# A change to a kernel

A Trainium2 kernel in raw Bass. Each change is traced through the code before it is run; then its result is given, and at the end why.

## The inputs

From the reference program:

~~~python
D_MODEL = 1024
BATCH = 1
SEQ = 1024
DEPTH = 1
NORM_EPS = 1e-6
GLA_HEADS = 4
GLA_DK = 64
GLA_DV = 128
GLA_GATE_RANK = 16
GLA_GATE_TEMP = 16.0
GLA_CHUNK = 64
GLA_KW = GLA_HEADS * GLA_DK
GLA_VW = GLA_HEADS * GLA_DV
HGRN_HEADS = 4
HGRN_DIM = 128
HGRN_CHUNK = 64
HGRN_W = HGRN_HEADS * HGRN_DIM
SSM_D_INNER = D_MODEL
SSM_HEAD_DIM = 64
SSM_HEADS = SSM_D_INNER // SSM_HEAD_DIM
SSM_GROUPS = 4
SSM_STATE = 128
SSM_CONV = 4
SSM_CHUNK = 128
SSM_CONV_DIM = SSM_D_INNER + 2 * SSM_GROUPS * SSM_STATE
N_BRANCHES = 3
MOE_GROUPS = 4
MOE_EXPERTS_PER_GROUP = 8
MOE_EXPERTS = MOE_GROUPS * MOE_EXPERTS_PER_GROUP
MOE_TOP_K = 2
MOE_FF = 512
MOE_BLOCK = 128
IN_SPLITS = (GLA_KW, GLA_KW, GLA_VW, GLA_GATE_RANK, GLA_VW,
             HGRN_W, HGRN_W, HGRN_W, HGRN_W,
             SSM_D_INNER, SSM_CONV_DIM, SSM_HEADS,
             N_BRANCHES * D_MODEL)
kernel_name = "hybrid_gla_hgrn2_ssd_hmoe"
~~~

The reference program's inputs, by name, type and shape:

~~~text
x: float32 [1, 1024, 1024]
norm1_w: float32 [1, 1024]
w_in: float32 [1, 1024, 9760]
gla_gk_up: float32 [1, 16, 256]
gla_gk_bias: float32 [1, 256]
gla_norm_w: float32 [1, 512]
hgrn_lb_logits: float32 [1, 512]
hgrn_norm_w: float32 [1, 512]
ssm_conv_w: float32 [1, 4, 2048]
ssm_conv_b: float32 [1, 2048]
ssm_dt_bias: float32 [1, 16]
ssm_a_log: float32 [1, 16]
ssm_d: float32 [1, 16]
ssm_norm_w: float32 [1, 1024]
w_br_gla: float32 [1, 512, 1024]
w_br_hgrn: float32 [1, 512, 1024]
w_br_ssm: float32 [1, 1024, 1024]
w_out: float32 [1, 1024, 1024]
norm2_w: float32 [1, 1024]
router_group_w: float32 [1, 1024, 4]
router_group_b: float32 [1, 4]
router_expert_w: float32 [1, 1024, 32]
router_expert_b: float32 [1, 32]
moe_w_gate: float32 [1, 32, 1024, 512]
moe_w_up: float32 [1, 32, 1024, 512]
moe_w_down: float32 [1, 32, 512, 1024]
final_norm_w: float32 [1024]
~~~

## The kernel

This version passes the check below. Parts that the changes do not touch are left out, as marked.

~~~python
import math
from contextlib import ExitStack
import numpy as np
import concourse.bass as bass
from concourse import mybir
F32 = mybir.dt.float32
F32R = mybir.dt.float32r
I32 = mybir.dt.int32
U32 = mybir.dt.uint32
U8 = mybir.dt.uint8
ALU = mybir.AluOpType
ACT = mybir.ActivationFunctionType
# ... lines 13 to 16 left out
CH = 128
# ... lines 18 to 65 left out
def norm1_and_decays(nc, io, dr, ident, h_hi, h_lo, w_raw, w_hi, w_lo, x_n, qk_stored):
# ... lines 67 to 73 left out
    with ExitStack() as ctx:
        sb = lambda name, shape, dt=F32: ctx.enter_context(nc.sbuf_tensor(name, shape, dt))
# ... lines 76 to 142 left out
        def _(sp):
# ... lines 144 to 183 left out
        def _(pool):
# ... lines 185 to 216 left out
        def _(act):
# ... lines 218 to 259 left out
        def _(dve):
# ... lines 261 to 308 left out
            def to_abs(q):
# ... lines 310 to 313 left out
                if q == 0:
                    own.link(nc.vector.tensor_copy(glow[:], acc[0][0:GLA_RANK, :]))
                    r = slice(DT, DT + 16)
                    nc.vector.tensor_scalar(xs[b][r, :], acc[0][r, :], dt_bias[r, :], None, ALU.add).then_inc(acc_free, 1)
                    dve.wait_ge(acc_free, 1)
                else:
                    r = slice(0, P)
# ... lines 321 to 328 left out
            for q in range(N_CHAIN):
# ... lines 330 to 337 left out
                if q == 0:
                    r = slice(DT, DT + 16)
# ... lines 340 to 353 left out
        def _(pe):
# ... lines 355 to 363 left out
            def half_tile(q, half, hi, lo):
                hs = slice(half * 512, half * 512 + 512)
                for k in range(KT):
                    if half == 0 and (q, k) in TURNS:
                        turn(TURNS[q, k])
                    for w, h in ((hi, h_hi), (hi, h_lo), (lo, h_hi)):
                        ins = nc.tensor.matmul(acc[q][:, hs], w[:, k, :], h[:, k, hs], start=k == 0 and w is hi and h is h_hi,
                                               stop=k == KT - 1 and w is lo, skip_group_check=True)
                if half:
                    ins.then_inc(mm_done, 1)
            def tile(q, hi, lo):
                for k in range(KT):
                    for w, h in ((hi, h_hi), (hi, h_lo), (lo, h_hi)):
                        for half in range(2):
                            hs = slice(half * 512, half * 512 + 512)
                            ins = nc.tensor.matmul(acc[q % 3][:, hs], w[:, k, :], h[:, k, hs],
                                                   start=k == 0 and w is hi and h is h_hi,
                                                   stop=k == KT - 1 and w is lo, skip_group_check=True)
# ... lines 382 to 385 left out
            for half in range(2):
                pe.wait_ge(h_ready, NCH // 2 * (half + 1))
                for q in range(FIRST):
                    if half == 0 and q < 2:
                        pe.wait_ge((v_split, w_split)[q], 1)
                    ws = slice((q - 1) * P, q * P)
                    half_tile(q, half, *((v_hi, v_lo) if q == 0 else (w_hi[0][:, :, ws], w_lo[0][:, :, ws])))
            def pair(i, q):
                pe.wait_ge(w_split, i + 1)
                for a in range(2):
# ... lines 396 to 399 left out
                    ws = slice(a * P, (a + 1) * P)
# ... lines 401 to 403 left out
            for g in range(GK_T):
                q = 1 + HF_T + g
                pe.wait_ge(acc_free, q - 2)
                for half in range(2):
                    hs = slice(half * 512, half * 512 + 512)
# ... lines 409 to 413 left out
def project(nc, io, dr, h_hi, h_lo, w_raw, w_hi, w_lo, l_raw, l_hi, l_lo, qk_stored, stored):
# ... lines 415 to 422 left out
    assert len(HEAD) + sum(n for _, n, _, _ in LOOPS) == 2 * PROJECT_STORES
    with ExitStack() as ctx:
        sb = lambda name, shape, dt=F32: ctx.enter_context(nc.sbuf_tensor(name, shape, dt))
# ... lines 426 to 457 left out
        def _(sp):
# ... lines 459 to 470 left out
        def _(pool):
# ... lines 472 to 488 left out
        def _(act):
# ... lines 490 to 518 left out
        def _(dve):
# ... lines 520 to 523 left out
            pairs, t0 = [(n, sum(m for _, m, _, _ in LOOPS[:q])) for q, (_, n, kind, _) in enumerate(LOOPS) if kind == "conv"][0]
# ... lines 525 to 544 left out
        def _(pe):
# ... lines 546 to 577 left out
def mixers(nc, io, dr, ident, h_hi, h_lo, l_raw, l_hi, l_lo, stored):
    LEVELS = [64 >> n for n in range(7)]
    NL = len(LEVELS)
    NE = NL + 1
    NS = NL + 2
    CT = 6
    QT = 8
    NH = GLA_HEADS + HG_HEADS
    N_PAR = 5
    HALF = P // 2
    GH = SSM_HEADS // SSM_GROUPS
    LAST = NCH - 1
    with ExitStack() as ctx:
        sb = lambda name, shape, dt=F32: ctx.enter_context(nc.sbuf_tensor(name, shape, dt))
        sem = semaphores(nc, ctx, stored)
        many = lambda n, name, shape, dt=F32: [sb(f"{name}{b}", shape, dt) for b in range(n)]
        q_in, k_in, b_in = many(2, "q_in", [P, QT, CH]), many(2, "k_in", [P, CT, CH]), many(2, "b_in", [P, CT, CH])
# ... lines 595 to 605 left out
        k_lv, q_lv = many(2, "k_lv", [P, CT * CH]), many(2, "q_lv", [P, QT * HALF])
# ... lines 607 to 613 left out
        mask_f = sb("mask_f", [P, HALF])
        mask = many(NL, "mask", [P, NH * HALF], U8)
# ... lines 616 to 620 left out
        psum = ctx.enter_context(nc.psum_tensor("psum", [P, 8, 512], F32))
        two = lambda n: psum[:, n:n + 2, :].rearrange("p a b -> p (a b)")
        sc_ps = [psum[:, 0, :], psum[:, 1, :]]
# ... lines 624 to 705 left out
        def _(sp):
# ... lines 707 to 710 left out
            def load_qk(c):
                b = c % 2
                sp.dma_start(k_in[b][:, 0:2, :], tiles(dr["qk"][256:512], c)).then_inc(qk_loaded[b], 16)
                sp.dma_start(k_in[b][:, 2:6, :], tiles(dr["k_hg"], c)).then_inc(qk_loaded[b], 16)
                gq = tiles(dr["qk"][0:256], c)
                for a in range(2):
                    r = slice(a * HALF, (a + 1) * HALF)
                    sp.dma_start(q_in[b][r, 2 * a:2 * a + 2, :], gq[r]).then_inc(qk_loaded[b], 16)
                sp.dma_start(q_in[b][:, 4:8, :], tiles(dr["silu_a"][512:1024], c)).then_inc(qk_loaded[b], 16)
# ... lines 720 to 730 left out
            def load_eb(c):
                for a in range(2):
                    sp.dma_start(eb_in[a * HALF:(a + 1) * HALF, :, :],
                                 dr["b_ssm"][a::2, c * CH:(c + 1) * CH].unsqueeze(0).to_broadcast([HALF, 8, CH])).then_inc(eb_loaded, 16)
# ... lines 735 to 752 left out
            for a in range(2):
                sp.dma_start(d_col[a * HALF:(a + 1) * HALF, :], io["ssm_d"][a::2].unsqueeze(0).to_broadcast([HALF, 8]))\
# ... lines 755 to 786 left out
        def _(pool):
            for b in range(2):
                nc.gpsimd.memset(q_in[b][:, 0:4, :], 0.0).then_inc(q_zeroed, 1)
            n = 0
            for lv, h in enumerate(LEVELS):
                nb = CH // (2 * h)
                if lv:
                    pool.wait_ge(mask_ready, lv)
# ... lines 795 to 812 left out
        def _(act):
# ... lines 814 to 835 left out
            def relative(c, lv):
                i, h = NE * c + lv, LEVELS[lv]
# ... lines 838 to 856 left out
            def body(c):
# ... lines 858 to 870 left out
                def differences(heads):
                    for h in heads:
# ... lines 873 to 895 left out
                nc.scalar.copy(flat(k_in[b][:]), mid_ps[:, 0:CT * P]).then_inc(kT_ready, 1)
# ... lines 897 to 929 left out
        def _(dve):
# ... lines 931 to 943 left out
            for b in range(2):
                own.link(nc.vector.memset(k_lv[b][:], 0.0))
            for lv in range(NL):
                dve.wait_ge(mask_sem, 3 * lv + 3)
                nc.vector.tensor_copy(mask[lv][:].rearrange("p (a h) -> p a h", h=HALF),
                                      mask_f[:].unsqueeze(1).to_broadcast([P, NH, HALF])).then_inc(mask_ready, 1)
# ... lines 950 to 953 left out
            def intra_in(c, s):
                dve.wait_ge(intra_ready, 2 * c + s + 1)
                ks = slice(4 * s, 4 * s + 4)
# ... lines 957 to 966 left out
            def dec(i):
                c, lv = divmod(i, NE)
# ... lines 969 to 971 left out
                if lv == 0:
# ... lines 973 to 976 left out
                if lv < NL:
                    h = LEVELS[lv]
# ... lines 979 to 1005 left out
            def body(c):
                b, h0 = c % 2, PREFIX + PER_CHUNK * c
                def factors(lv):
                    h, e = LEVELS[lv], ex[(NE * c + lv) % 3]
                    dve.wait_ge(e_ready, NE * c + lv + 1)
                    v = lambda x: x.rearrange("p (n w) -> p n w", w=2 * h)
                    k6 = v(flat(k_in[b][:]))
                    q8 = q_in[b][:].rearrange("p a (n w) -> p a n w", w=2 * h)
                    e6 = e[:].rearrange("p (a n w) -> p a n w", a=CT, w=2 * h)
                    ql = q_lv[lv % 2][:].rearrange("p (a n h) -> p a n h", a=QT, h=h)
                    tt(v(k_lv[lv % 2][:])[:, :, 0:h], k6[:, :, 0:h], v(e[:])[:, :, 0:h], ALU.mult)
                    tt(ql[:, 0:2], q8[:, 0:2, :, h:2 * h], e6[:, 0:2, :, h:2 * h], ALU.mult)
                    tt(ql[:, 2:8], q8[:, 2:8, :, h:2 * h], e6[:, :, :, h:2 * h], ALU.mult).then_inc(qk_ready, 1)
                def diagonal_in(a):
# ... lines 1020 to 1024 left out
                    nc.vector.copy_predicated(score[:, a * 512:(a + 1) * 512], mask_d[:], sc_ps[a]).then_inc(score_ready, 1)
                def scores_in(lv):
                    n, h = NS * c + 2 + lv, LEVELS[lv]
# ... lines 1028 to 1031 left out
                    nc.vector.copy_predicated(score[:].rearrange("p (n w) -> p n w", w=2 * h)[:, :, h:2 * h],
                                              v(mask[lv][:]), v(sc_ps[lv % 2])).then_inc(score_ready, 1)
# ... lines 1034 to 1073 left out
                factors(5)
                late(h0 + 1)
                scores_in(4)
                factors(6)
                dve.wait_ge(xT_ready, c + 1)
                tt(xdt[:], mid_ps.rearrange("p (h e) -> p h e", e=SSM_HD),
                   tok[:, c, 1, :].unsqueeze(2).to_broadcast([P, SSM_HEADS, SSM_HD]), ALU.mult).then_inc(xdt_ready, 1)
                scores_in(5)
                dec(i0 + 8)
                dve.wait_ge(e_ready, NE * c + NE)
                dve.wait_ge(qk_ready, NE * c + NL)
                tt(k_in[b][:], k_in[b][:], ex[(NE * c + NL) % 3][:].rearrange("p (a t) -> p a t", t=CH), ALU.mult).then_inc(qk_ready, 1)
                dve.wait_ge(eb6_ready, c + 1)
                tt(q_in[b][:, 0:2, :], q_in[b][:, 0:2, :], b_in[b][:, 0:2, :], ALU.mult)
                tt(q_in[b][:, 2:8, :], q_in[b][:, 2:8, :], b_in[b][:], ALU.mult).then_inc(q_dec_ready, 1)
                scores_in(6)
                dve.wait_ge(wexp_ready, c + 1)
                dve.wait_ge(cbm_ready, c + 1)
                w4 = wmat[:].rearrange("p (g r) t -> p g r t", r=GH)
                tt(w4, w4, cbm[:].unsqueeze(2).to_broadcast([P, SSM_GROUPS, GH, CH]), ALU.mult).then_inc(w_ready, 1)
                if c:
                    ssm_out(c - 1)
                dec(i0 + 9)
                dec(i0 + 10)
                late(h0 + 2)
                dve.wait_ge(small_ready, c + 1)
                dve.wait_ge(inter_ready, c + 1)
                if c:
                    dve.wait_ge(yb_ready, c)
                tt(yt[:], inter_ps.rearrange("p (k t) -> p k t", t=CH), eb_in[:], ALU.mult).then_inc(inter_used, 1)
                late(h0 + 3)
                dve.wait_ge(upd_ready, c + 1)
                own.link(tt(state[:], state[:], b_in[b][:, :, CH - 1:CH].to_broadcast([P, CT, P]), ALU.mult))
                tt(state[:], state[:], mid_ps[:, 0:CT * P].rearrange("p (a e) -> p a e", e=P), ALU.add).then_inc(state_ready, 1)
                dve.wait_ge(inter_used, c + 1)
                intra_in(c, 0)
            project_stored(dve)
            for i in range(3):
                dec(i)
            late(1)
            for c in range(NCH):
                if c == 1:
                    dve.wait_ge(par_in, 16 * N_PAR)
                body(c)
            intra_in(LAST, 1)
            x_in_sum(LAST)
            z_gated(LAST)
            gla_hgrn_out(LAST)
            for h in range(PREFIX + PER_CHUNK * NCH - 1, LATE_H):
                late(h)
            ssm_out(LAST)
        @block.tensor
        def _(pe):
            at = [0]
            def fill(n):
                for _ in range(n):
                    h, i = divmod(at[0], LATE_MM)
                    at[0] += 1
                    t, half, k, q = h // 2, h % 2, i // 3, i % 3
                    bank = late_bank(h)
                    if i == 0:
                        if t >= 2:
                            pe.wait_ge(l_split, t - 1)
                        before = [g for g in range(h) if late_bank(g) == bank]
                        if before:
                            pe.wait_ge(l_evicted, before[-1] + 1)
                        if bank == 0:
                            pe.wait_ge(inter_used, NCH)
                    w, x = ((l_hi, h_hi), (l_hi, h_lo), (l_lo, h_hi))[q]
                    ins = nc.tensor.matmul(psum[:, bank, :], w[t % 2][:, k, :], x[:, k, half * 512:half * 512 + 512],
                                           start=i == 0, stop=i == LATE_MM - 1, skip_group_check=True)
                    if i == LATE_MM - 1:
                        ins.then_inc(l_done, 1)
            SLOT = LATE_MM // 3
            def heads():
                for h in range(GLA_HEADS):
                    yield h, h // 2 + 2 * (h % 2), h // 2, slice(HALF * (h % 2), HALF * (h % 2) + HALF)
                for h in range(HG_HEADS):
                    yield GLA_HEADS + h, 4 + h, 2 + h, slice(0, P)
            def level(c, lv):
# ... lines 1154 to 1163 stand in the diff
                pe.wait_ge(qk_loaded[b], 80 * turns(c))
# ... lines 1165 to 1174 stand in the diff
                pe.wait_ge(o_used, c + 1)
                for g in range(SSM_GROUPS):
                    ins = nc.tensor.matmul(o_ps[:, g * 256:(g + 1) * 256], bT[:, g, :], xdt[:, g * GH:(g + 1) * GH, :], start=True, stop=True)
                ins.then_inc(hupd_ready, 1)
            def ssm_means(c):
                pe.wait_ge(sq2_ready, c + 1)
                pe.wait_ge(ms_read, c + 1)
                s2 = yb.rearrange("p (g a) t -> p a g t", a=2)
                for a in range(2):
                    ins = nc.tensor.matmul(mid_ps[:, 0:512], mean_b[:], s2[:, a], start=a == 0, stop=a == 1)
                ins.then_inc(ms2_ready, 1)
            def intra(c, s):
                if s == 0:
                    pe.wait_ge(w_ready, c + 1)
                    pe.wait_ge(bT_ready, c + 1)
                else:
                    pe.wait_ge(intra_used, 2 * c + 1)
                for h in range(s * 8, s * 8 + 8):
                    r = slice(HALF * (h % 2), HALF * (h % 2) + HALF)
                    k = h // 2 - 4 * s
                    ins = nc.tensor.matmul(ssm_ps[r, k * CH:(k + 1) * CH], xdt[:, h, :], wmat[:, h, :], start=True, stop=True,
                                           skip_group_check=True)
                ins.then_inc(intra_ready, 1)
            def body(c):
                b = c % 2
                diagonal(c)
                if c:
                    intra(c - 1, 1)
                fill(SLOT)
                level(c, 0)
                fill(SLOT)
                level(c, 1)
                fill(SLOT)
                level(c, 2)
                pe.wait_ge(bc_loaded, 16 * (c + 1))
                if c:
                    pe.wait_ge(intra_used, 2 * c)
                else:
                    pe.wait_ge(tok_ready, 1)
                for g in range(SSM_GROUPS):
                    ins = nc.tensor.matmul(ssm_ps[:, g * CH:(g + 1) * CH], bc_in[:, g, :], bc_in[:, 4 + g, :], start=True, stop=True)
                ins.then_inc(cb_ready, 1)
                fill(SLOT)
                level(c, 3)
                if c:
                    ssm_state(c - 1)
                fill(SLOT)
                if c:
                    ssm_means(c - 1)
                pe.wait_ge(cbm_ready, c + 1)
                for g in range(SSM_GROUPS):
                    ins = nc.tensor.transpose(ssm_ps[:, g * P:(g + 1) * P], bc_in[:, g, :], ident[:])
                ins.then_inc(bT_ps_ready, 1)
                fill(SLOT)
                level(c, 4)
                fill(SLOT)
                pe.wait_ge(x_loaded, 16 * (c + 1))
                if c:
                    pe.wait_ge(ms2_read, c)
                for k in range(8):
                    ins = nc.tensor.transpose(mid_ps[:, k * P:(k + 1) * P], x_in[:, k, :], ident[:])
                ins.then_inc(xT_ready, 1)
                fill(SLOT)
                level(c, 5)
                fill(SLOT)
                level(c, 6)
                fill(2 * SLOT)
                pe.wait_ge(qk_ready, NE * c + NE)
                pe.wait_ge(xdt_ready, c + 1)
                for a in range(CT):
                    ins = nc.tensor.transpose(mid_ps[:, a * P:(a + 1) * P], k_in[b][:, a, :], ident[:])
                ins.then_inc(kT_ps_ready, 1)
                fill(SLOT)
                pe.wait_ge(v_loaded, 16 * (c + 1))
                pe.wait_ge(q_dec_ready, c + 1)
                pe.wait_ge(score_ready, NS * c + NS)
                if c:
                    pe.wait_ge(state_ready, c)
                    pe.wait_ge(hst_ready, c)
                for h, qa, a, r in heads():
                    nc.tensor.matmul(o_ps[:, h * CH:(h + 1) * CH], v_in[:, h, :], score[:, h * CH:(h + 1) * CH], start=True, stop=False)
                    ins = nc.tensor.matmul(o_ps[:, h * CH:(h + 1) * CH], state[:, a, :], q_in[b][:, qa, :], start=False, stop=True)
# ... lines 1257 to 1264 left out
                for h, qa, a, r in heads():
                    ins = nc.tensor.matmul(mid_ps[r, a * P:(a + 1) * P], k_in[b][:, a, r], v_in[:, h, :], start=True, stop=True,
                                           skip_group_check=True)
# ... lines 1268 to 1301 left out
def merge_and_route(nc, io, dr, ident, w_raw, y_raw, recs, recs_in):
# ... lines 1303 to 1319 left out
    with ExitStack() as ctx:
        sb = lambda name, shape, dt=F32: ctx.enter_context(nc.sbuf_tensor(name, shape, dt))
# ... lines 1322 to 1350 left out
        psum = ctx.enter_context(nc.psum_tensor("mpsum", [P, 8, 512], F32))
# ... lines 1352 to 1425 left out
        def _(sp):
# ... lines 1427 to 1517 left out
        def _(pool):
# ... lines 1519 to 1550 left out
        def _(act):
# ... lines 1552 to 1651 left out
        def _(dve):
# ... lines 1653 to 1663 left out
            def rest_y(p):
                dve.wait_ge(y_hi_ready, p + 1)
                q = p % PIECES
                ks = slice(q * PK, (q + 1) * PK)
# ... lines 1668 to 1731 left out
            def places(i):
# ... lines 1733 to 1743 left out
                for pick, (o1, ix, r, w) in enumerate(((oh1, i1, r1, w1), (oh2, i2, r2, w2))):
                    cs = slice(c0, c0 + n)
# ... lines 1746 to 1831 left out
        def _(pe):
# ... lines 1833 to 1886 left out
            def out_piece(p):
# ... lines 1888 to 1890 left out
                for c in OUT0:
                    if p == 0 and c != HC - 1:
                        pe.wait_ge(merged_ready, DM - 1 if c == 0 else DM)
                    for k in (2 * p, 2 * p + 1):
                        pe.wait_ge(merged_ready, k + 1)
                        for q, (m, w) in enumerate(((m_hi, hi), (m_hi, lo), (m_lo, hi))):
                            for half in range(2):
                                at = (k - 2 * p) * D + half * 512
                                ins = nc.tensor.matmul(psum[:, out_bank(c) + half, :], m[:, k, c * CH:(c + 1) * CH], w[:, at:at + 512],
                                                       start=k == 0 and q == 0, stop=k == KT - 1 and q == 2, skip_group_check=True)
# ... lines 1901 to 1948 left out
def experts_first_slabs(nc, io, dr, ident, dn_raw, gu_raw, x2_kept, x2_tail, final_w, recs, recs_in, todo, todo_in, pairs, pairs_in):
    LAST = N_EXPERTS - 1
    FK = FF // P
    with ExitStack() as ctx:
        sb = lambda name, shape, dt=F32: ctx.enter_context(nc.sbuf_tensor(name, shape, dt))
        sem = semaphores(nc, ctx, [recs_in])
        many = lambda n, name, shape, dt=F32: [sb(f"{name}{b}", shape, dt) for b in range(n)]
# ... lines 1956 to 2001 left out
        def _(sp):
# ... lines 2003 to 2040 left out
        def _(pool):
# ... lines 2042 to 2067 left out
        def _(act):
# ... lines 2069 to 2073 left out
            def down(e, p):
# ... lines 2075 to 2080 left out
                raw, hi, _ = down_buffers(e, p)
# ... lines 2082 to 2116 left out
        def _(dve):
# ... lines 2118 to 2151 left out
        def _(pe):
# ... lines 2153 to 2158 left out
            def down(e):
                pe.wait_ge(hT_split, e + 1)
                wait_past(pe, y_ready, e)
                for p in range(DN):
                    pe.wait_ge(dn_ready, DN * e + (p + 1))
                    _, hi, lo = down_buffers(e, p)
                    for k in range(DK):
                        for q, (h, w) in enumerate(((hT_hi, hi), (hT_hi, lo), (hT_lo, hi))):
                            for half in range(2):
                                hs = slice(half * 512, half * 512 + 512)
# ... lines 2169 to 2200 left out
def experts_further_slabs(nc, io, dr, ident, todo, todo_in, pairs, pairs_in):
    FK = FF // P
    with ExitStack() as ctx:
        sb = lambda name, shape, dt=F32: ctx.enter_context(nc.sbuf_tensor(name, shape, dt))
# ... lines 2205 to 2248 left out
        def _(sp):
# ... lines 2250 to 2262 left out
        def _(pool):
# ... lines 2264 to 2287 left out
        def _(act):
# ... lines 2289 to 2298 left out
        def _(dve):
# ... lines 2300 to 2306 left out
        def _(pe):
            def body(n, place, expert):
# ... lines 2309 to 2323 left out
                for k in range(FK):
                    for half in range(2):
                        hs = slice(half * 512, half * 512 + 512)
# ... lines 2327 to 2329 left out
def finish(nc, out, ident, x2, final_w, todo_in, pairs, pairs_in):
    ON_PE = (1, 3, 4, 6)
    with ExitStack() as ctx:
        sb = lambda name, shape, dt=F32: ctx.enter_context(nc.sbuf_tensor(name, shape, dt))
# ... lines 2334 to 2348 left out
        def _(sp):
# ... lines 2350 to 2354 left out
        def _(pe):
            for n, c in enumerate(ON_PE):
                pe.wait_ge(pairs_in[c], 16)
                for half in range(2):
                    hs = slice(half * 512, half * 512 + 512)
# ... lines 2360 to 2363 left out
        def _(dve):
# ... lines 2365 to 2386 left out
        def _(act):
# ... lines 2388 to 2395 left out
def build(nc, io, out):
    dr = {name: nc.dram_tensor(f"s_{name}", shape, dt).ap() for name, shape, dt in (
# ... lines 2398 to 2411 left out
    with ExitStack() as ctx:
# ... lines 2413 to 2426 left out
        many = lambda n, name, shape: [ctx.enter_context(nc.sbuf_tensor(f"{name}{b}", shape, F32, side="right")) for b in range(n)]
# ... lines 2428 to 2442 left out
def kernel(**inputs):
# ... lines 2444 to 2447 left out
    def tiles(w, k):
        e, rows, cols = w.shape
# ... lines 2450 to 2461 left out
    io = {name: nc.dram_tensor(name, a.shape, mybir.dt.from_np(a.dtype), kind="ExternalInput").ap() for name, a in layer.items()}
# ... lines 2463 to 2466 left out
~~~

## The check

Each version is built for the chip and then run in the instruction-level simulator with its race detector on. The run must end, and the outputs must be finite and agree with the reference within bounds. A version can fail by a data race, a semaphore race, a deadlock, NaN or inf, wrong values, a read of memory that it has not written, or a refusal by the build. The simulator fills memory that was never written with NaN and refuses most reads of bytes that still belong to an earlier tile.

## Change 1, to the kernel above

~~~diff
--- before.py
+++ after.py
@@ -1154,10 +1154,14 @@
                 pe.wait_ge(qk_ready, NE * c + lv + 1)
                 pe.wait_ge(score_ready, NS * c + lv + 1)
                 ql = q_lv[lv % 2][:].rearrange("p (a n) -> p a n", n=HALF)
+                out = sc_ps[lv % 2].rearrange("p (a n) -> p a n", n=HALF)
                 for a in range(CT):
                     n, q2 = (2 * a, ql[:, a:4:2, :]) if a < 2 else (a + 2, ql[:, a + 2:a + 3, :])
-                    ins = nc.tensor.matmul(sc_ps[lv % 2][:, n * HALF:(n + q2.shape[1]) * HALF], k_lv[lv % 2][:, a * CH:(a + 1) * CH],
-                                           q2, start=True, stop=True)
+                    for s in range(2 if lv else 1):
+                        r = slice(s * HALF, (s + 1) * HALF)
+                        w = slice(s * (HALF // 2), (s + 1) * (HALF // 2)) if lv else slice(0, HALF)
+                        ins = nc.tensor.matmul(out[r, n:n + q2.shape[1], w], k_lv[lv % 2][:, a * CH + s * HALF:a * CH + (s + 1) * HALF],
+                                               q2[:, :, w], start=True, stop=True, skip_group_check=True)
                 ins.then_inc(sc_ready, 1)
             def diagonal(c):
                 b = c % 2
@@ -1165,10 +1169,11 @@
                 if c:
                     pe.wait_ge(inter_used, c)
                 for half in range(2):
-                    for h, qa, a, r in heads():
+                    for h, qa, a, _ in heads():
                         if h // 4 == half:
-                            ins = nc.tensor.matmul(sc_ps[half][:, (h % 4) * CH:(h % 4 + 1) * CH], k_in[b][:, a, :], q_in[b][:, qa, :],
-                                                   start=True, stop=True)
+                            for r in (slice(0, HALF), slice(HALF, CH)) if c else (slice(0, CH),):
+                                ins = nc.tensor.matmul(sc_ps[half][r, (h % 4) * CH + r.start:(h % 4) * CH + r.stop],
+                                                       k_in[b][:, a, r], q_in[b][:, qa, r], start=True, stop=True, skip_group_check=True)
                     ins.then_inc(sc_ready, 1)
             def ssm_state(c):
                 pe.wait_ge(xw_ready, c + 1)
~~~

### Trace

1. The hunks in order.
 - Hunk 1, `level(c, lv)`: adds `out`, a `p (a n)` view of `sc_ps[lv % 2]` (PSUM bank 0 or 1) with 8 slots of 64 columns. Each matmul of the `a` loop becomes one (lv 0) or two (lv ≥ 1) matmuls, with 64 stationary columns `k_lv[...][:, a*CH + s*HALF : ...]`, output rows `r`, output and query columns `w`, and `skip_group_check=True`.
 - Hunk 2, `diagonal(c)`: `heads()`' row slice is discarded. For c > 0 each head's 128×128 product becomes two 64×64 products on the block diagonal; for c = 0 it stays 128×128. Banks 0 and 1, `k_in[b]` and `q_in[b]` are touched. Semaphores and their counts do not change in either hunk.

2. Which products does `level` still compute at lv 0? `LEVELS[0] = 64`, so `factors(0)` writes `v(k_lv[0][:])[:, :, 0:h]`, columns 0..63 of each 128-column tile, and packs queries 64..127 of each head into 64 columns of `ql`. The loop `for s in range(2 if lv else 1)` gives s = 0, r = 0:64, w = 0:64. The stationary slice is `a*128 : a*128+64`, so all 64 keys meet all 64 queries. Nothing that level 0 needs is dropped.

3. And at lv ≥ 1?
 - lv 1: h = 32 and pairs of blocks have width 64. Pair 0 has keys 0..31 and queries 32..63, packed into columns 0..31. Pair 1 has keys 64..95 and queries 96..127, in columns 32..63. s = 0 computes rows 0:64 × columns 0:32, and s = 1 computes rows 64:128 × columns 32:64. Both pairs are covered.
 - lv 3: h = 8, eight pairs of width 16. Pairs 0..3 have keys below 64 and packed columns 0..31; pairs 4..7 fill the rest.
 - lv 6: h = 1, 64 pairs; pair j has key 2j and column j. j < 32 gives key < 64 and column < 32.

 No pair crosses the line at token 64 for h ≤ 32, so the dropped quarters hold only cross-pair products.

4. Were the cross-pair products ever used? `scores_in` does `copy_predicated(score...[:, :, h:2 * h], v(mask[lv][:]), v(sc_ps[lv % 2]))`. The lines that build `mask_f` are left out. The printed `factors` shows that only `0:h` of each pair is rewritten in `k_lv`, with two buffers shared by seven levels. At level 0 of chunk 1, columns 64..127 of `k_lv[0]` therefore hold leftovers of levels 2, 4 and 6. A full product with those could be right only if the mask excludes them, and cross-pair products of live keys belong to other levels. The mask must therefore select within pairs only, which lies inside the computed blocks.

5. Are the head indices and shapes right? a = 0: `q2 = ql[:, 0:4:2, :]`, shape [128, 2, 64], n = 0, so out slots 0:2. a = 1: tiles 1 and 3 go to slots 2:4. a = 2: tile 4 goes to slot 4. a = 5: tile 7 goes to slot 7, the last of eight. `heads()` gives (h 0, qa 0), (1, 2), (2, 1), (3, 3), which is the same slot order. `out[r, n:n+2, w]` is [64, 2, 32] at lv ≥ 1, and `q2[:, :, w]` is [128, 2, 32]: equal free shapes. At lv 0 both are [.., 2, 64].

6. Are the new operands legal on TensorE? Contraction spans all 128 partitions. 64 stationary columns give an output of 64 partitions starting at 0 or 64. The Trainium skill's TensorE page has the output's start partition choose the column tile, at 0/32/64/96, so 64 is a legal start. Each output stays inside one 2 KiB bank, and every later output dimension steps along the free axis. `intra` writes `ssm_ps[r, ...]` in the same geometry with 128 contracted rows.

7. Could two column tiles writing one bank collide? The two matmuls s = 0 and s = 1 use the same full set of rows and different column tiles. The skill's PSUM page allows different column tiles to write disjoint partitions of a bank at the same time; the prohibition is for different row tiles, and there are none here.

8. Now the serious suspicion: does VectorE read PSUM that nobody wrote? `copy_predicated` reads all 128 rows and all columns of `sc_ps[lv % 2]`, while `level` now leaves half the bank untouched (at lv 0, rows 64:128; at lv ≥ 1, two off-diagonal quarters).
 - The first trip is `body(0)`, which starts with `diagonal(0)`. There `(slice(0, CH),)` is taken since c = 0, so half 0 writes heads 0..3: rows 0:128, columns 0:512 of bank 0. Half 1 writes heads 4..7 over all of bank 1.
 - Then `level(0, 0)` overwrites rows 0:64 of bank 0, and rows 64:128 keep chunk 0's diagonal products, which are finite. `level(0, 1)` does the same in bank 1.
 - Chunk 1: `diagonal(1)` writes only the blocks, and what remains is older finite contents of the banks.

 The `if c else` branch is what initialises the bytes.

9. Does a start flag make the unwritten half unreadable? `start=True` clears written-bits over the bank × touched quadrants, and the PSUM page says data are kept and stay readable by VectorE. No matmul here accumulates: each is `start=True, stop=True`. With s = 1 only quadrants 2 and 3 are touched. Clearing bits of a neighbouring head's finished columns changes no data.

10. Diagonal for c > 0: what is needed? The levels 64, 32, ..., 1 cover every key earlier than its query, so only key = query is left for the two diagonal copies through `mask_d` (its construction is left out). Block 0:64 × 0:64 goes to rows 0:64, columns `(h % 4)*128 + 0 : +64`. Block 64:128 goes to rows 64:128, columns +64 : +128. Every key = query position lies in one of the two. Last head: h = 7 gives 384 + 64 : 384 + 128 = 448:512, in bounds. At c = 0, `r.start = 0` and `r.stop = 128` reproduce the former slice.

11. Is the order still closed? `level` waits `score_ready >= NS*c + lv + 1` with NS = 9. For c = 0: lv 0 needs 1 (diagonal half 0 has left bank 0), lv 1 needs 2, lv 2 needs 3 (level 0 read out). Level 6 needs 7, the readout of level 4. At chunk 5, level 0 needs 46, one past the 45 of five full chunks.

 `ins` is the last matmul issued (a = 5, s = 1, or s = 0 at lv 0), and the TensorE page has matmuls complete in program order, so `sc_ready` still means that all are done. In `diagonal` the increment comes once per half, after h = 3 and after h = 7, each after its last block. Two increments per chunk, as before.

12. Can another user of banks 0 and 1 disturb the leftovers? `diagonal` waits `pe.wait_ge(inter_used, c)`, and `fill` enters bank 0 only after `inter_used` reaches NCH. Any leftovers come from PE writes earlier in its own order than the `sc_ready` that VectorE waits on, so the wider read is ordered after them too. They are finite, and the predicate discards them.

13. Names: `out`, `s`, `w` and `r` are local to the two functions; `_` replaces the unused `r` in `diagonal`, so the inner `r` shadows nothing needed.

14. Weighing: the riskiest new access is the full-bank predicated read of rows that `level` no longer writes. It is closed by the full 128-row product in chunk 0, `if c else (slice(0, CH),)`. Unseen mask lines leave a small doubt. The forecast is a pass.

Verdict before the run: it passes the check (chance of passing: 92 in 100).

### Result

The version passed the check. It also gave the right result on a Trainium2 chip.

## Why change 1 passed

A near version read memory that it had not written, or went out of bounds:

~~~text
RuntimeError: Attempt to read data for psum tensor psum (id: 7) accessed memory that's potentially conflicting with
  - ps0 (line 431, 
~~~

From that version to this one:

~~~diff
--- before.py
+++ after.py
@@ -1172,7 +1172,6 @@
                     for h, qa, a, _ in heads():
                         if h // 4 == half:
-                            for s in range(2):
-                                r = slice(s * HALF, (s + 1) * HALF)
-                                ins = nc.tensor.matmul(sc_ps[half][r, (h % 4) * CH + s * HALF:(h % 4) * CH + (s + 1) * HALF],
+                            for r in (slice(0, HALF), slice(HALF, CH)) if c else (slice(0, CH),):
+                                ins = nc.tensor.matmul(sc_ps[half][r, (h % 4) * CH + r.start:(h % 4) * CH + r.stop],
                                                        k_in[b][:, a, r], q_in[b][:, qa, r], start=True, stop=True, skip_group_check=True)
                     ins.then_inc(sc_ready, 1)
~~~

The place that could break is the full-bank read in `diagonal_in`: `copy_predicated(score[...], mask_d[:], sc_ps[a])` takes all 128 rows and 512 columns of bank 0 or 1 whatever the mask selects. `scores_in` likewise reads all of `sc_ps[lv % 2]`, while the new `level` writes only half of it.

The deciding line is `for r in (slice(0, HALF), slice(HALF, CH)) if c else (slice(0, CH),)`. At c = 0 each head gets a 128×128 product, so four heads fill bank 0 and four fill bank 1, each bank before its own first read. Later chunks and levels may leave quarters alone, because those already hold finite products of this PSUM tensor.

The near version used the two 64×64 blocks in chunk 0 too. The quarters off the diagonal then still belonged to an earlier tensor. The message names `psum` as the tensor read and `ps0` as the one in conflict; the reading instruction is not printed, but likely it is the first diagonal `copy_predicated`. That rule comes from the message and the stated check.

The values are safe because the dropped quarters hold no in-pair or key = query product. The PSUM page supports the rest: `first_mm` clears bits, not data, and different column tiles may share a bank.

The trace in hindsight. Step 8 decided it: it asked whether VectorE reads PSUM that nobody wrote and closed it with the chunk 0 branch, the very line that separates the near version. It spoke of unwritten bytes; the message shows bytes of the earlier tensor `ps0`, cured by the same line. One sentence of step 8 is false: `level(0, 1)` does not do "the same in bank 1". At lv 1 it writes rows 0:64 × columns 0:32 and rows 64:128 × columns 32:64 of each slot, and the other two quarters keep the diagonal products; the conclusion stands, since those are finite too. The counts hold: NS = 9, level 6 of chunk 0 needs 7, level 0 of chunk 5 needs 46. Steps 4 and 10 inferred the contents of `mask_f` and `mask_d`, whose construction is left out; the correct result, on the chip as well, settles that doubt.

To carry over. When matmuls are narrowed to the blocks a mask keeps, check that the masked read still covers only bytes that this tensor has written, in the first trip above all: a predicate limits what is stored, not what is read.
